# A change to a kernel

A Trainium2 kernel in Tile. Each change is traced through the code before it is run; then its result is given, and at the end why.

## The inputs

From the reference program:

~~~python
D_MODEL = 2048
BATCH = 1
SEQ = 256
DEPTH = 1
MIX_WIDTH = D_MODEL
RWKV_WIDTH = MIX_WIDTH // 2
RWKV_HEAD = 64
RWKV_HEADS = RWKV_WIDTH // RWKV_HEAD
DECAY_LORA = 64
AAA_LORA = 64
GATE_LORA = 160
RWKV_LN_EPS = 64e-5
ATT_WIDTH = MIX_WIDTH - RWKV_WIDTH
ATT_HEAD = 128
ATT_HEADS = ATT_WIDTH // ATT_HEAD
ATT_KV_HEADS = 2
IDX_HEADS = 16
IDX_HEAD = 64
TOPK_MAX = 256
Q_BLOCK = 128
ROPE_THETA = 500000.0
N_MEM = 256
CROSS_HEADS = 4
CROSS_HEAD = 128
D_FF = 4 * D_MODEL
NORM_EPS = 1e-5
RWKV_SPLITS = (RWKV_WIDTH, RWKV_WIDTH, RWKV_WIDTH, DECAY_LORA, AAA_LORA, GATE_LORA)
ATT_SPLITS = (ATT_WIDTH, ATT_KV_HEADS * ATT_HEAD, ATT_KV_HEADS * ATT_HEAD,
              IDX_HEADS * IDX_HEAD, IDX_HEAD, IDX_HEADS)
RWKV_COLS = sum(RWKV_SPLITS)
ATT_COLS = sum(ATT_SPLITS)
IN_COLS = RWKV_COLS + ATT_COLS
kernel_name = 'hybrid_rwkv7_dsa_block'
~~~

The reference program's inputs, by name, type and shape:

~~~text
x: float32 [1, 256, 2048]
mem: float32 [1, 256, 2048]
positions: int32 [1, 256]
norm_mix: float32 [1, 2048]
w_in: float32 [1, 2048, 6000]
rwkv_mu: float32 [1, 3360]
w_decay0: float32 [1, 1024]
w_decay_up: float32 [1, 64, 1024]
a0: float32 [1, 1024]
a_up: float32 [1, 64, 1024]
g_up: float32 [1, 160, 1024]
k_k: float32 [1, 1024]
k_a: float32 [1, 1024]
r_k: float32 [1, 16, 64]
lnx_w: float32 [1, 1024]
lnx_b: float32 [1, 1024]
w_mix_out: float32 [1, 2048, 2048]
norm_cross: float32 [1, 2048]
norm_mem: float32 [1, 2048]
w_q_cross: float32 [1, 2048, 512]
w_kv_cross: float32 [1, 2048, 1024]
w_o_cross: float32 [1, 512, 2048]
norm_mlp: float32 [1, 2048]
w_up: float32 [1, 2048, 8192]
w_down: float32 [1, 8192, 2048]
norm_final: float32 [2048]
~~~

## The kernel

This version passes the check below. Parts that the changes do not touch are left out, as marked.

~~~python
import math
from contextlib import ExitStack
import numpy as np
import concourse.bass as bass
import concourse.tile as tile
from concourse import mybir
# ... lines 7 to 12 stand in the diff
AX = mybir.AxisListType
PSUM = bass.MemoryType.PSUM
DRAM = bass.MemoryType.DRAM
P = 128
D = 2048
T = 256
NK = D // P
RW = 1024
HALF = 512
NG = 2
GJ = 4
C = 64
NCH = T // C
AH, AD, AKV = 8, 128, 2
IH, ID = 16, 64
NSEL = 64
CH = 4
# ... lines 30 to 49 left out
def _par_layout():
    off = 0
    for name, n in (("g_mix", NK), ("g_mem", NK), ("g_cross", NK), ("g_mlp", NK), ("mu", 27),
                    ("w0", 8), ("a0", 8), ("kk", 8), ("ka", 8), ("rk", 8), ("lw", 8), ("lb", 8),
                    ("ident", P), ("ones", P), ("gmask", P), ("scan", T), ("causal", P), ("freq", 16)):
        _PAR[name] = (off, n)
# ... lines 56 to 62 stand in the diff
def hybrid_block(ctx: ExitStack, tc: tile.TileContext, I, out, dbg=None):
    nc = tc.nc
    V, S, G, TE = nc.vector, nc.scalar, nc.gpsimd, nc.tensor
    const = ctx.enter_context(tc.tile_pool(name="const", bufs=1))
# ... lines 67 to 73 stand in the diff
            nc.sync.dma_start(dbg[name], ap)
    def s8(shape, name, dt=F32):
# ... lines 76 to 94 stand in the diff
        o, n = _PAR[name]
        if j is None:
            return par[:, o:o + n]
        return par[:, o + j:o + j + 1]
    ident, ones_b, gmask = pc("ident"), pc("ones"), pc("gmask")
    def stream(pack, i, n):
        raw = wpool.tile([P, 1024], F32, tag="raw", bufs=NRAW, name="raw")
        nc.sync.dma_start(raw[:, :n], pack[i][:, :n])
        hi = wpool.tile([P, 1024], F32R, tag="whi", bufs=NHL, name="whi")
# ... lines 104 to 107 left out
    def gemm(pack, ncol, kts, xt, blocks, nk=1, hook=None):
        nbank = 1 + max(b[3] for b in blocks)
        banks = [psg.tile([P, 512], F32, tag="g", name=f"gb{b}") for b in range(nbank)]
        for chunk, k in enumerate(range(0, kts, nk)):
            if hook and k in hook:
                hook[k]()
            n = min(nk, kts - k)
            hi, lo = stream(pack, chunk, n * ncol)
            for kind, col, w, bank, sel in blocks:
                for a in range(n):
# ... lines 118 to 124 stand in the diff
                        TE.matmul(o, wh, xh, start=st_, stop=False, skip_group_check=True)
                        TE.matmul(o, wh, xl, start=False, stop=False, skip_group_check=True)
                        TE.matmul(o, wl, xh, start=False, stop=last, skip_group_check=True)
                    else:
                        o = banks[bank][:, :w]
                        xh, xl = xh[:, sel * P:sel * P + P], xl[:, sel * P:sel * P + P]
# ... lines 131 to 157 stand in the diff
        u = const.tile([P, 2], F32, name=name + "u")
        V.tensor_reduce(v, ssp, axis=AX.X, op=ALU.add)
        V.tensor_scalar(v, v, 1.0 / D, EPS, op0=ALU.mult, op1=ALU.add)
        S.activation(u, v, AF.Sqrt)
        V.reciprocal(y, u)
        V.tensor_tensor(u, y, y, op=ALU.mult)
        V.tensor_tensor(u, u, v, op=ALU.mult)
        V.tensor_scalar(u, u, -0.5, 1.5, op0=ALU.mult, op1=ALU.add)
# ... lines 166 to 193 stand in the diff
    oka = const.tile([P, 8], F32, name="oka")
    lneps = const.tile([P, 1], F32, name="lneps")
    V.tensor_scalar(hw0, pc("w0"), 0.5, None, op0=ALU.mult)
    V.tensor_scalar(ha0, pc("a0"), 0.5, None, op0=ALU.mult)
# ... lines 198 to 201 left out
    nc.scalar.dma_start(lora, I["lora"])
    gup = s4([P, RW], "gup")
    nc.scalar.dma_start(gup, I["gup"][0:P])
    gup2 = s4([32, RW], "gup2")
    nc.scalar.dma_start(gup2, I["gup"][P:160])
    def shift_bank(bank, tiles):
# ... lines 208 to 227 stand in the diff
        for t_ in (sg, sg2):
            S.activation(t_, t_, AF.Tanh, scale=0.5)
            V.tensor_scalar(t_, t_, 0.5, 0.5, op0=ALU.mult, op1=ALU.add)
    def gates():
# ... lines 232 to 248 stand in the diff
                G.memset(vp[g][:, :, 0:C], 0.0)
                G.memset(vp[g][:, :, C + T:], 0.0)
                dst, base = vp[g][:, :, C:C + T], 16
            elif which == "k":
                kx[g] = s4([P, GJ, T], "kx")
                dst, base = kx[g], 8
            else:
                rx[g] = s4([P, GJ, T], "rx")
                dst, base = rx[g], 0
            for b in range(2):
                shift_bank(banks[hf * 2 + b],
                           [(P, base + g * GJ + b * 2 + h, dst[:, b * 2 + h, :]) for h in range(2)])
    st = {}
    c3 = lambda ap: ap.rearrange("p (c t) -> p c t", t=C)
    def rwkv_elem(g):
        AR = s8([P, NCH, GJ, 2, C], "AR")
        BK = s8([P, NCH, GJ, 2, C], "BK")
        bv = s4([P, GJ, T], "bv")
        PC = const.tile([P, NCH, GJ], F32, tag="PC", bufs=2, name="PC")
        st[g] = dict(AR=AR, BK=BK, bv=bv, PC=PC)
        for j in range(GJ):
# ... lines 270 to 307 stand in the diff
            S.activation(bv[:, j, :], bv[:, j, :], AF.Identity, bias=pc("lb", J))
            V.scalar_tensor_tensor(AR[:, :, j, 0, :], c3(k_), nkk[:, J:J + 1], Pp[:, :, 0:C],
                                   op0=ALU.mult, op1=ALU.mult)
            G.tensor_tensor(AR[:, :, j, 1, :], c3(r_), Pp[:, :, 1:], op=ALU.mult)
            G.tensor_tensor(a_, a_, Pi, op=ALU.mult)
            V.scalar_tensor_tensor(a_, k_, pc("kk", J), a_, op0=ALU.mult, op1=ALU.mult)
            for e in range(2):
# ... lines 315 to 328 stand in the diff
                              AR[half[e], c, j].rearrange("p a t -> p (a t)"), start=True, stop=True)
# ... lines 330 to 335 stand in the diff
                r = slice(32 * q, 32 * q + 32)
                G.tensor_copy(nd[r, 2 * i:2 * i + 2], Gm[i][r, :, e, :, 32 * b:32 * b + 32])
        ndd = dram.tile([4, NCH * GJ, 32, 32], F32, name=f"ndd{g}")
        for q in range(4):
            nc.sync.dma_start(ndd[q].rearrange("c s t -> s c t"),
                              nd[32 * q:32 * q + 32].rearrange("s c j t -> s (c j) t"))
        Nb = s4([64, 32, 32], "Nb")
# ... lines 343 to 349 stand in the diff
                                 BK[half[e], c + q // GJ, q % GJ].rearrange("p a t -> p (a t)"),
# ... lines 351 to 360 stand in the diff
            if w > 0:
# ... lines 362 to 367 stand in the diff
        ubd = Ub.rearrange("p s t -> p (s t)")
# ... lines 369 to 379 stand in the diff
        s["U"] = U
        for e in range(2):
            G.memset(U[64 * e + 32:64 * e + 64, :, 0:32], 0.0)
        for q in range(4):
# ... lines 384 to 395 stand in the diff
            for e in range(2):
                r1, r2 = rows[e]
                TE.matmul(p1[r2, q * 32:q * 32 + 32], Gm[c // 2][r1, c % 2, e, j, 32:64], ut[r1, q, :],
                          start=True, stop=True)
        for e in range(2):
            r2 = rows[e][1]
            V.tensor_copy(t1[r2].rearrange("p q t -> p (q t)"), p1[r2])
        for q in range(NCH * GJ):
            for e in range(2):
                r1, r2 = rows[e]
                TE.matmul(p2[r1, q * 32:q * 32 + 32], t1[r2, q, :], U[r2, q, 32:64],
                          start=True, stop=True)
# ... lines 408 to 413 stand in the diff
                G.tensor_copy(Gm[i][h, :, e, :, 0:C], AR[h, 2 * i:2 * i + 2, :, 0, :])
    def rwkv_state(g, yt):
        s = st[g]
        AR, Gms, bkt, X, U, PC, bv = (s[n] for n in ("AR", "Gm", "bkt", "X", "U", "PC", "bv"))
# ... lines 418 to 425 stand in the diff
        je = [(j, e) for j in range(GJ) for e in range(2)]
        for c in range(NCH):
            Gm = Gms[c // 2][:, c % 2]
            for e in range(2):
                if c == 0:
# ... lines 431 to 456 stand in the diff
                    V.tensor_tensor(Sn, src, Sp, op=ALU.add)
# ... lines 458 to 464 stand in the diff
                    TE.matmul(o, Sp[half[e], j, :], AR[half[e], c, j, 1, :], start=True, stop=False)
# ... lines 466 to 481 stand in the diff
            y3 = y.rearrange("p (j t) -> p j t", j=GJ)
            G.tensor_tensor(y3, y3, lwb[:, :, None].to_broadcast([P, GJ, C]), op=ALU.mult)
            ts_ = slice(c * C, c * C + C)
            G.tensor_tensor(y3, y3, bv[:, :, ts_], op=ALU.add)
# ... lines 486 to 491 stand in the diff
    def rope_tables():
        ang = const.tile([P, 2, 16], F32, name="ang")
        pf = const.tile([P, 2], F32, name="pf")
        V.tensor_copy(pf, pos_i)
        V.tensor_tensor(ang, pf[:, :, None].to_broadcast([P, 2, 16]),
                        pc("freq")[:, None, :].to_broadcast([P, 2, 16]), op=ALU.mult)
        magic = 12582912.0
        for w, shift in ((0, 0.25), (1, 0.0)):
            kq = const.tile([P, 2, 16], F32, name=f"kq{w}")
            r = const.tile([P, 2, 16], F32, name=f"rr{w}")
            V.tensor_scalar(kq, ang, 1.0 / TWO_PI, shift, op0=ALU.mult, op1=ALU.add)
            V.tensor_scalar(kq, kq, magic, None, op0=ALU.add)
            V.tensor_scalar(kq, kq, magic, None, op0=ALU.subtract)
            src = ang
            for part in PI_PARTS:
                V.scalar_tensor_tensor(r, kq, -part, src, op0=ALU.mult, op1=ALU.add)
                src = r
            if w == 0:
                V.tensor_scalar(r, r, math.pi / 2, None, op0=ALU.add)
            lim = 3.1415925
            V.tensor_scalar(r, r, lim, -lim, op0=ALU.min, op1=ALU.max)
            S.activation(sc[:, w], r, AF.Sin)
    att = {}
    def att_panel(i):
# ... lines 516 to 536 stand in the diff
            G.tensor_tensor(tv[3], x1, sn, op=ALU.mult)
            V.tensor_tensor(x1, tv[0], tv[1], op=ALU.subtract)
            V.tensor_tensor(x2, tv[2], tv[3], op=ALU.add)
# ... lines 540 to 580 stand in the diff
                    if h == 0:
                        V.tensor_scalar(acc[:, :n], rel[:, :n], w, None, op0=ALU.mult)
# ... lines 583 to 589 stand in the diff
                            fill=-1e30, base=0, channel_multiplier=1)
            for _ in range(NSEL // 8):
# ... lines 592 to 623 stand in the diff
                V.tensor_scalar(mx[:, 0:1], mx[:, 0:1], -scale, None, op0=ALU.mult)
                S.activation(sm[:, :n], sm[:, :n], AF.Exp, bias=mx[:, 0:1], scale=scale,
                             accum_out=mx[:, 1:2])
                V.reciprocal(mx[:, 1:2], mx[:, 1:2])
                V.tensor_scalar(sm[:, :n], sm[:, :n], mx[:, 1:2], None, op0=ALU.mult)
# ... lines 629 to 655 stand in the diff
        cv = s4([P, 2, 512], "cv")
        for b in range(2):
            V.tensor_tensor(ckT[:, 2 * b:2 * b + 2, :], banks[b].rearrange("p (n t) -> p n t", n=2),
                            rsm_bc[:, None, :].to_broadcast([P, 2, T]), op=ALU.mult)
# ... lines 660 to 688 stand in the diff
                q = pan * 2 + b
                dst = hres[q // 2][:, t, q % 2 * 512:q % 2 * 512 + 512]
# ... lines 691 to 708 stand in the diff
                        rsc_bc[:, None, :].to_broadcast([P, 2, T]), op=ALU.mult)
    oh = s4([P, CH, T], "coh", F32R)
# ... lines 711 to 770 stand in the diff
    nc.scalar.dma_start(gfin, bass.AP(tensor=I["gfin"].tensor, offset=I["gfin"].offset, ap=[[0, P], [1, D]]))
# ... lines 772 to 778 stand in the diff
def _chunks(w, nk=1):
    k, n = w.shape
    kt = k // P
    full = kt // nk * nk
    a = w[:full * P].reshape(full // nk, nk, P, n).transpose(0, 2, 1, 3).reshape(full // nk, P, nk * n)
# ... lines 784 to 790 left out
def _host(inputs):
    f = {k: np.asarray(v) for k, v in inputs.items()}
    A = {}
# ... lines 794 to 799 left out
    for i, pr in enumerate(RKV):
# ... lines 801 to 847 left out
def kernel(**inputs):
    import concourse.bacc as bacc
    from concourse.bass_utils import run_bass_kernel_spmd
    A = _host(inputs)
    nc = bacc.Bacc("TRN2", target_bir_lowering=False, num_devices=1)
    I = {k: nc.dram_tensor("in_" + k, a.shape, mybir.dt.from_np(a.dtype), kind="ExternalInput").ap()
# ... lines 854 to 859 left out
~~~

## The check

Each version is built for the chip and then run in the instruction-level simulator with its race detector on. The run must end, and the outputs must be finite and agree with the reference within bounds. A version can fail by a data race, a semaphore race, a deadlock, NaN or inf, wrong values, a read of memory that it has not written, or a refusal by the build. The simulator fills memory that was never written with NaN and refuses most reads of bytes that still belong to an earlier tile. Tile gives a tile its slot at its first write; tiles of one tag take their slots in the order in which the code first writes them, while other ready work may be reordered; a deadlock over slots is found when the kernel is built.

## Change 1, to the kernel above

~~~diff
--- before.py
+++ after.py
@@ -7,6 +7,7 @@
 from concourse._compat import with_exitstack
 F32 = mybir.dt.float32
 F32R = mybir.dt.float32r
+BF16 = mybir.dt.bfloat16
 I32 = mybir.dt.int32
 AF = mybir.ActivationFunctionType
 ALU = mybir.AluOpType
@@ -56,7 +57,7 @@
         off += n
     return off
 NPAR = _par_layout()
-N8, N4, N2, N1 = 12, 8, 6, 12
+N8, N4 = 12, 8
 NRAW, NHL = 4, 3
 RKV = ((("k", 0), ("r", 0)), (("v", 0),), (("k", 1), ("r", 1)), (("v", 1),))
 @with_exitstack
@@ -67,7 +68,7 @@
     wpool = ctx.enter_context(tc.tile_pool(name="wpool", bufs=1))
     sb = ctx.enter_context(tc.tile_pool(name="sb", bufs=1))
     psg = ctx.enter_context(tc.tile_pool(name="psg", bufs=4, space=PSUM))
-    pss = ctx.enter_context(tc.tile_pool(name="pss", bufs=4, space=PSUM))
+    pss = ctx.enter_context(tc.tile_pool(name="pss", bufs=2, space=PSUM))
     dram = ctx.enter_context(tc.tile_pool(name="dram", bufs=1, space=DRAM))
     def dump(name, ap):
         if dbg is not None and name in dbg:
@@ -76,19 +77,46 @@
         return sb.tile(shape, dt, tag="s8", bufs=N8, name=name)
     def s4(shape, name, dt=F32):
         return sb.tile(shape, dt, tag="s4", bufs=N4, name=name)
-    def s2(shape, name, dt=F32):
-        return sb.tile(shape, dt, tag="s2", bufs=N2, name=name)
-    def s1(shape, name, dt=F32):
-        return sb.tile(shape, dt, tag="s1", bufs=N1, name=name)
-    def small_ps(name="sps"):
-        t = pss.tile([P, 512], F32, tag="s", name=name)
-        return t
+    def tr1(shape, name, dt=F32):
+        return sb.tile(shape, dt, tag="r1", bufs=10, name=name)
+    def tr2(shape, name, dt=F32):
+        return sb.tile(shape, dt, tag="r2", bufs=2, name=name)
+    def td1(shape, name, dt=F32):
+        return sb.tile(shape, dt, tag="d1", bufs=6, name=name)
+    def td2(shape, name, dt=F32):
+        return sb.tile(shape, dt, tag="d2", bufs=2, name=name)
+    def psr(name):
+        return pss.tile([P, 512], F32, tag="r", bufs=2, name=name)
+    def psd(name):
+        return pss.tile([P, 512], F32, tag="d", bufs=2, name=name)
+    done, now = {}, [0.0]
+    def mark(key):
+        done[key] = now[0]
+    def run(*gens):
+        live = [[0.0, g, None] for g in gens]
+        while live:
+            ready = [e for e in live if e[2] is None or e[2] in done]
+            assert ready, [e[2] for e in live]
+            for e in ready:
+                if e[2] is not None:
+                    e[0] = max(e[0], done[e[2]])
+                    e[2] = None
+            e = min(ready, key=lambda e: e[0])
+            now[0] = e[0]
+            try:
+                r = next(e[1])
+            except StopIteration:
+                live.remove(e)
+                continue
+            if isinstance(r, str):
+                e[2] = r
+            else:
+                e[0] += r
     def load_half(name, key, q):
         t_ = s8([P, 2, 1024], f"{name}{q}")
         for t in range(2):
             nc.sync.dma_start(t_[:, t, :], I[key][t * P:(t + 1) * P, q * 1024:(q + 1) * 1024])
         return t_
-    x_tm = [load_half("x_tm", "x", q) for q in range(2)]
     par = const.tile([P, NPAR], F32, name="par")
     nc.scalar.dma_start(par, I["par"])
     def pc(name, j=None):
@@ -118,7 +146,7 @@
                     first, last = k + a == 0, k + a == kts - 1
                     c0 = a * ncol + col
                     wh, wl = hi[:, c0:c0 + w], lo[:, c0:c0 + w]
-                    xh, xl = xt[k + a]
+                    xh, xl = operand(xt, k + a)
                     if kind == "B":
                         o = banks[bank][:w, sel * T:sel * T + T]
                         st_ = first and sel == 0
@@ -131,27 +159,38 @@
                         TE.matmul(o, xh, wh, start=first, stop=False)
                         TE.matmul(o, xh, wl, start=False, stop=False)
                         TE.matmul(o, xl, wh, start=False, stop=last)
+            yield sum(b[2] if b[0] == "A" else T for b in blocks) * n * 3 * 0.000422
         return banks
+    def operand(xt, k):
+        if len(xt) > 2:
+            return xt[k]
+        h, l = xt[k // 8]
+        return h[:, k % 8, :], l[:, k % 8, :]
+    def now_(gen):
+        while True:
+            try:
+                next(gen)
+            except StopIteration as e:
+                return e.value
     def b_blocks(ms):
         return [("B", c, m, i // 2, i % 2) for i, (c, m) in enumerate(ms)]
     def a_blocks(n, w):
         return [("A", b * w, w, b * 2 + t, t) for b in range(n) for t in range(2)]
-    def transpose_in(src, gname, xt, k_lo, k_hi):
-        th = s8([P, 8, T], "xth", F32R)
-        tl = s8([P, 8, T], "xtl", F32R)
+    def transpose_in(src, gname, xt, k_lo, k_hi, src_k=0):
+        if k_lo % 8 == 0:
+            xt.append((s8([P, 8, T], "xth", F32R), s8([P, 8, T], "xtl", F32R)))
+        th, tl = xt[-1]
         for k in range(k_lo, k_hi, 2):
-            pt = small_ps("ptr")
+            pt = psd("ptr")
             for a in range(2):
                 for t in range(2):
-                    TE.transpose(pt[:, a * T + t * P:a * T + t * P + P],
-                                 src[(k + a) // 8][:, t, (k + a) % 8 * P:(k + a) % 8 * P + P], ident)
+                    TE.transpose(pt[:, a * T + t * P:a * T + t * P + P], src(t, k + a), ident)
             for a in range(2):
                 g = pc(gname, k + a)
                 pa = pt[:, a * T:a * T + T]
-                h, l = th[:, k + a - k_lo, :], tl[:, k + a - k_lo, :]
+                h, l = th[:, (k + a) % 8, :], tl[:, (k + a) % 8, :]
                 S.activation(h, pa, AF.Copy, scale=g)
                 V.scalar_tensor_tensor(l, pa, g, h.bitcast(F32), op0=ALU.mult, op1=ALU.subtract)
-                xt.append((h, l))
     def rs_from(ssp, name):
         v = const.tile([P, 2], F32, name=name + "v")
         y = const.tile([P, 2], F32, name=name + "y")
@@ -166,28 +205,26 @@
         V.tensor_tensor(y, y, u, op=ALU.mult)
         return y
     def rs_row(rs, name):
-        pt = small_ps("rsr")
+        pt = psd("rsr")
         for t in range(2):
             TE.transpose(pt[:, t * P:t * P + P], rs[:, t:t + 1].to_broadcast([P, P]), ident)
-        r = const.tile([P, T], F32, name=name)
+        r = const.tile([P, T], F32, tag="bc", bufs=2, name=name)
         V.tensor_copy(r, pt[:, :T])
         return r
     def sumsq(ap, acc):
-        scr = s2([P, 512], "scr")
+        scr = td1([P, 512], "scr", BF16)
         S.activation(scr, ap, AF.Square, accum_out=acc)
     def new_ssp(name):
         return const.tile([P, 2, 4], F32, name=name)
-    def sumsq_full(src, name):
-        ssp = new_ssp(name)
-        for t in range(2):
-            for q in range(4):
-                sumsq(src[q // 2][:, t, q % 2 * 512:q % 2 * 512 + 512], ssp[:, t, q:q + 1])
-        return ssp
     xt = []
-    transpose_in(x_tm, "g_mix", xt, 0, 8)
-    transpose_in(x_tm, "g_mix", xt, 8, 16)
-    rs_x = rs_from(sumsq_full(x_tm, "ssx"), "rsx")
-    rsx_bc = rs_row(rs_x, "rsx_bc")
+    ssx = new_ssp("ssx")
+    def x_quarter(q):
+        x_ = s8([P, 2, 512], "x_tm")
+        for t in range(2):
+            nc.sync.dma_start(x_[:, t, :], I["x"][t * P:(t + 1) * P, q * 512:(q + 1) * 512])
+        transpose_in(lambda t, k: x_[:, t, k % 4 * P:k % 4 * P + P], "g_mix", xt, 4 * q, 4 * q + 4)
+        for t in range(2):
+            sumsq(x_[:, t, :], ssx[:, t, q:q + 1])
     hw0 = const.tile([P, 8], F32, name="hw0")
     ha0 = const.tile([P, 8], F32, name="ha0")
     nkk = const.tile([P, 8], F32, name="nkk")
@@ -208,20 +245,25 @@
         n = len(tiles)
         m = max(t[0] for t in tiles)
         pt = sb.tile([P, 2, T + 1], F32, tag="pt", bufs=2, name="pt")
-        df = s2([P, 2, T], "df")
+        df = tr2([P, 2, T], "df")
         G.memset(pt[:m, :n, 0:1], 0.0)
         V.tensor_tensor(pt[:m, :n, 1:], bank[:m, :n * T].rearrange("p (n t) -> p n t", n=n),
-                        rsx_bc[:m, None, :].to_broadcast([m, n, T]), op=ALU.mult)
+                        nx["bc"][:m, None, :].to_broadcast([m, n, T]), op=ALU.mult)
         G.tensor_tensor(df[:m, :n], pt[:m, :n, :T], pt[:m, :n, 1:], op=ALU.subtract)
         for a, (mm, mu, o) in enumerate(tiles):
             V.scalar_tensor_tensor(o, df[:mm, a], pc("mu", mu)[:mm], pt[:mm, a, 1:],
                                    op0=ALU.mult, op1=ALU.add)
     lx = const.tile([P, T], F32, name="lx")
-    sg = s1([P, T], "sg")
-    sg2 = s1([32, T], "sg2")
-    gts = {}
+    sg = tr1([P, T], "sg")
+    sg2 = tr1([32, T], "sg2")
+    gts, nx = {}, {}
     def misc_panel():
-        banks = gemm(I["w_misc"], 288, NK, xt, b_blocks([(0, P), (P, P), (2 * P, 32)]), nk=3)
+        hook = {0: lambda: x_quarter(0)}
+        hook.update({k: (lambda q=q: x_quarter(q)) for q, k in ((1, 3), (2, 6), (3, 12))})
+        banks = yield from gemm(I["w_misc"], 288, NK, xt, b_blocks([(0, P), (P, P), (2 * P, 32)]), nk=3,
+                                hook=hook)
+        nx["rs"] = rs_from(ssx, "rsx")
+        nx["bc"] = rs_row(nx["rs"], "rsx_bc")
         shift_bank(banks[0], [(P, 24, lx), (P, 25, sg)])
         shift_bank(banks[1], [(32, 26, sg2)])
         S.activation(lx[0:64], lx[0:64], AF.Tanh)
@@ -232,17 +274,18 @@
         for g in range(NG):
             gts[g] = s4([P, GJ, T], "gt")
             for jj in range(0, GJ, 2):
-                gp = small_ps("gp")
+                gp = psr("gp")
                 for j in (jj, jj + 1):
                     J = g * GJ + j
                     o = gp[:, (j - jj) * T:(j - jj) * T + T]
                     TE.matmul(o, gup[:, J * P:J * P + P], sg, start=True, stop=False)
                     TE.matmul(o, gup2[:, J * P:J * P + P], sg2, start=False, stop=True)
                 S.activation(gts[g][:, jj:jj + 2, :].rearrange("p j t -> p (j t)"), gp, AF.Copy)
+                yield 1.7
     kx, rx, vp = {}, {}, {}
     def rkv_panel(i):
         n = len(RKV[i])
-        banks = gemm(I[f"w_rkv{i}"], n * 512, NK, xt, b_blocks([(b * P, P) for b in range(4 * n)]), nk=3 - n)
+        banks = yield from gemm(I[f"w_rkv{i}"], n * 512, NK, xt, b_blocks([(b * P, P) for b in range(4 * n)]), nk=3 - n)
         for hf, (which, g) in enumerate(RKV[i]):
             if which == "v":
                 vp[g] = s8([P, GJ, T + 2 * C], "vp")
@@ -270,38 +313,38 @@
             J = g * GJ + j
             k_, r_, v_ = kx[g][:, j, :], rx[g][:, j, :], vp[g][:, j, C:C + T]
             if j % 2 == 0:
-                zb = [small_ps("zw"), small_ps("za")]
+                zb = [psr("zw"), psr("za")]
                 for a in range(2):
                     for i in range(2):
                         h = slice(64 * i, 64 * i + 64)
                         TE.matmul(zb[i][:, a * T:a * T + T], lora[h, (J + a) * P:(J + a) * P + P], lx[h],
                                   start=True, stop=True)
             zw, za = (b_[:, (j % 2) * T:(j % 2) * T + T] for b_ in zb)
-            lw = s1([P, T], "lw")
+            lw = tr1([P, T], "lw")
             S.activation(lw, zw, AF.Tanh, bias=hw0[:, J:J + 1], scale=0.5)
             V.tensor_scalar(lw, lw, -0.5 * DEC, -0.5 * DEC, op0=ALU.mult, op1=ALU.add)
-            a_ = s1([P, T], "a_")
+            a_ = tr1([P, T], "a_")
             S.activation(a_, za, AF.Tanh, bias=ha0[:, J:J + 1], scale=0.5)
             V.tensor_scalar(a_, a_, 0.5, 0.5, op0=ALU.mult, op1=ALU.add)
-            cum = s1([P, T], "cum")
+            cum = tr1([P, T], "cum")
             V.tensor_tensor_scan(cum, pc("scan"), lw, 0.0, op0=ALU.mult, op1=ALU.add)
-            Pp = s1([P, NCH, C + 1], "Pp")
+            Pp = tr1([P, NCH, C + 1], "Pp")
             G.memset(Pp[:, :, 0:1], 1.0)
             S.activation(Pp[:, :, 1:], c3(cum), AF.Exp)
-            Pi = s1([P, T], "Pi")
+            Pi = tr1([P, T], "Pi")
             S.activation(Pi, cum, AF.Exp, scale=-1.0)
             G.tensor_copy(PC[:, :, j], Pp[:, :, C])
-            sq = s1([P, T], "sq")
+            sq = tr1([P, T], "sq")
             S.activation(sq, k_, AF.Square, scale=pc("kk", J))
-            kp = s1([P, T], "kp")
+            kp = tr1([P, T], "kp")
             V.tensor_scalar(kp, a_, pc("ka", J), oka[:, J:J + 1], op0=ALU.mult, op1=ALU.add)
             G.tensor_tensor(kp, kp, k_, op=ALU.mult)
-            rkk = s1([P, T], "rkk")
+            rkk = tr1([P, T], "rkk")
             V.scalar_tensor_tensor(rkk, r_, pc("rk", J), kp, op0=ALU.mult, op1=ALU.mult)
-            ss = small_ps("ss")
+            ss = psr("ss")
             TE.matmul(ss[:, :T], ones_b, sq, start=True, stop=True)
             TE.matmul(ss[:, T:], ones_b, rkk, start=True, stop=True)
-            inv = s1([P, T], "inv")
+            inv = tr1([P, T], "inv")
             V.tensor_scalar(inv, ss[:, :T], 1e-24, None, op0=ALU.max)
             V.reciprocal(inv, inv)
             V.tensor_tensor(bv[:, j, :], ss[:, T:], v_, op=ALU.mult)
@@ -315,14 +358,15 @@
                 h = slice(64 * e, 64 * e + 64)
                 V.tensor_tensor(BK[h, :, j, e, :], c3(a_)[h], c3(inv)[h], op=ALU.mult)
                 V.tensor_tensor(BK[h, :, j, 1 - e, :], c3(kp)[h], c3(Pi)[h], op=ALU.mult)
+            yield 7.0
     def rwkv_gram(g):
         s = st[g]
         AR, BK = s["AR"], s["BK"]
         Gm = [s8([P, 2, 2, GJ, P], f"Gm{i}") for i in range(2)]
-        nd = s2([P, NCH, GJ, 32], "nd")
+        nd = tr2([P, NCH, GJ, 32], "nd")
         half = [slice(0, 64), slice(64, 128)]
         for c in range(NCH):
-            pgs = [small_ps(f"pg{e}") for e in range(2)]
+            pgs = [psr(f"pg{e}") for e in range(2)]
             for j in range(GJ):
                 for e in range(2):
                     TE.matmul(pgs[e][:, j * P:j * P + P], BK[half[e], c, j].rearrange("p a t -> p (a t)"),
@@ -330,6 +374,7 @@
             for e in range(2):
                 V.tensor_tensor(Gm[c // 2][:, c % 2, e], pgs[e].rearrange("p (q t) -> p q t", t=P),
                                 gmask[:, None, :].to_broadcast([P, GJ, P]), op=ALU.mult)
+            yield 2.5
         for i in range(2):
             for q in range(4):
                 e, b = divmod(q, 2)
@@ -343,7 +388,7 @@
         nc.sync.dma_start(Nb.rearrange("p s t -> p (s t)"), ndd.rearrange("q c s t -> (q c) (s t)"))
         bkt = s8([P, 2, NCH, GJ, C], "bkt")
         for c in range(0, NCH, 2):
-            pbs = [small_ps(f"pb{e}") for e in range(2)]
+            pbs = [psr(f"pb{e}") for e in range(2)]
             for q in range(2 * GJ):
                 for e in range(2):
                     TE.transpose(pbs[e][:, q * C:q * C + C],
@@ -351,10 +396,11 @@
                                  ident[half[e], 64 * e:64 * e + 64])
             for e in range(2):
                 S.activation(bkt[:, e, c:c + 2].rearrange("p c j k -> p (c j k)"), pbs[e], AF.Copy)
+            yield 2.0
         X = s8([P, NCH, GJ, 2, C], "X")
         vpg = vp[g]
         for w in range(NCH + 1):
-            pv = small_ps("pv")
+            pv = psr("pv")
             for j in range(GJ):
                 TE.transpose(pv[:, j * P:j * P + P], vpg[:, j, w * C:w * C + P], ident)
             pv4 = pv.rearrange("p (j e v) -> p j e v", j=GJ, e=2)
@@ -362,6 +408,7 @@
                 S.activation(X[0:64, w - 1, :, 1, :], pv4[0:64, :, 1, :], AF.Copy)
             if w < NCH:
                 S.activation(X[64:128, w, :, 0, :], pv4[64:128, :, 0, :], AF.Copy)
+            yield 0.7
         s.update(Gm=Gm, bkt=bkt, X=X)
         Ub = s4([64, 32, 32], "Ub")
         V.tensor_copy(Ub, Nb)
@@ -369,11 +416,13 @@
         V.memset(bass.AP(tensor=ubd.tensor, offset=ubd.offset, ap=[list(ubd.ap[0]), [33, 32]]), 1.0)
         for j in range(1, 31):
             n = 31 - j
-            tmp = s1([64, 256], "tmp")
+            tmp = tr1([64, 256], "tmp")
             tv = tmp[:, :j * n].rearrange("p (s t) -> p s t", t=n)
             V.tensor_tensor(tv, Ub[:, 0:j, j:j + 1].to_broadcast([64, j, n]),
                             Nb[:, j:j + 1, j + 1:32].to_broadcast([64, j, n]), op=ALU.mult)
             V.tensor_tensor(Ub[:, 0:j, j + 1:32], Ub[:, 0:j, j + 1:32], tv, op=ALU.add)
+            if j % 4 == 0:
+                yield 2.0
         ubs = dram.tile([4, NCH * GJ, 32, 32], F32, name=f"ubs{g}")
         nc.sync.dma_start(ubs.rearrange("q c s t -> (q c) (s t)"), ubd)
         U = s4([P, NCH * GJ, C], "U")
@@ -384,12 +433,13 @@
             b = q % 2
             r = slice(32 * q, 32 * q + 32)
             nc.sync.dma_start(U[r, :, 32 * b:32 * b + 32], ubs[q].rearrange("c s t -> s c t"))
-        ut = s2([P, NCH * GJ, 32], "ut")
+        yield 8.0
+        ut = tr2([P, NCH * GJ, 32], "ut")
         for e in range(2):
             r = slice(64 * e, 64 * e + 32)
             V.transpose(ut[r], U[r, :, 0:32])
-        p1, p2 = small_ps("p1"), small_ps("p2")
-        t1 = s2([P, NCH * GJ, 32], "t1")
+        p1, p2 = psr("p1"), psr("p2")
+        t1 = tr2([P, NCH * GJ, 32], "t1")
         rows = [(slice(64 * e, 64 * e + 32), slice(64 * e + 32, 64 * e + 64)) for e in range(2)]
         for q in range(NCH * GJ):
             c, j = divmod(q, GJ)
@@ -408,6 +458,7 @@
         for e in range(2):
             r1 = rows[e][0]
             V.tensor_copy(U[r1, :, 32:64], p2[r1].rearrange("p (q t) -> p q t", t=32))
+        yield 3.0
         for i in range(2):
             for e in range(2):
                 h = slice(64 * e, 64 * e + 64)
@@ -418,8 +469,7 @@
         gt = gts[g]
         yh = s4([P, GJ, T], "yh", F32R)
         yl = s4([P, GJ, T], "yl", F32R)
-        for j in range(GJ):
-            yt.append((yh[:, j, :], yl[:, j, :]))
+        yt.append((yh, yl))
         Sp = None
         half = [slice(0, 64), slice(64, 128)]
         lwb = pc("lw")[:, g * GJ:g * GJ + GJ]
@@ -431,26 +481,28 @@
                     G.memset(X[half[e], 0, :, e, :], 0.0)
                 else:
                     V.tensor_copy(X[half[e], c, :, e, :], Sp[half[e]])
-            pr = small_ps("pr")
+            pr = psr("pr")
             for j, e in je:
                 TE.matmul(pr[half[e], j * C:j * C + C], Gm[:, e, j, 0:C], X[:, c, j, e, :],
                           start=True, stop=True)
-            rhs = s1([P, GJ, C], "rhs")
+            yield 1.5
+            rhs = tr1([P, GJ, C], "rhs")
             V.tensor_copy(rhs.rearrange("p j v -> p (j v)"), pr[:, :GJ * C])
-            pa = small_ps("pa")
+            pa = psr("pa")
             for j, e in je:
                 TE.matmul(pa[half[e], j * C:j * C + C], U[half[e], c * GJ + j, :], rhs[half[e], j, :],
                           start=True, stop=True)
             for e in range(2):
                 V.tensor_copy(X[half[e], c, :, e, :],
                               pa[half[e], :GJ * C].rearrange("p (j v) -> p j v", j=GJ))
+            yield 2.5
             Sn = None
             if c < NCH - 1:
-                pst = small_ps("pst")
+                pst = psr("pst")
                 for j, e in je:
                     TE.matmul(pst[half[e], j * C:j * C + C], bkt[:, e, c, j, :], X[:, c, j, e, :],
                               start=True, stop=True)
-                Sn = s1([P, GJ, C], "Sn")
+                Sn = tr1([P, GJ, C], "Sn")
                 src = pst[:, :GJ * C].rearrange("p (j v) -> p j v", j=GJ)
                 pcb = PC[:, c, :, None].to_broadcast([P, GJ, C])
                 if Sp is not None:
@@ -458,7 +510,8 @@
                     V.tensor_tensor(Sn, Sn, pcb, op=ALU.mult)
                 else:
                     V.tensor_tensor(Sn, src, pcb, op=ALU.mult)
-            py = small_ps("py")
+            yield 2.5
+            py = psr("py")
             for j, e in je:
                 o = py[half[e], j * C:j * C + C]
                 if Sp is not None:
@@ -466,16 +519,17 @@
                 TE.matmul(o, X[:, c, j, e, :], Gm[:, e, j, C:2 * C], start=Sp is None, stop=True)
             Sp = Sn
             n = GJ * C
-            y = s1([P, n], "y")
+            y = tr1([P, n], "y")
             S.activation(y, py[:, :n], AF.Copy)
-            pm = small_ps("pm")
+            pm = psr("pm")
             TE.matmul(pm[:, :n], ones_b, y, start=True, stop=True)
             V.scalar_tensor_tensor(y, pm[:, :n], -1.0 / C, y, op0=ALU.mult, op1=ALU.add)
-            sq = s1([P, n], "ysq")
+            yield 2.5
+            sq = tr1([P, n], "ysq")
             S.activation(sq, y, AF.Square)
-            pvv = small_ps("pvv")
+            pvv = psr("pvv")
             TE.matmul(pvv[:, :n], ones_b, sq, start=True, stop=True)
-            sd = s1([P, n], "ysd")
+            sd = tr1([P, n], "ysd")
             S.activation(sd, pvv[:, :n], AF.Sqrt, bias=lneps, scale=1.0 / C)
             V.reciprocal(sd, sd)
             V.tensor_tensor(y, y, sd, op=ALU.mult)
@@ -486,6 +540,7 @@
             V.tensor_tensor(y3, y3, gt[:, :, ts_], op=ALU.mult)
             S.activation(yh[:, :, ts_], y3, AF.Copy)
             V.tensor_tensor(yl[:, :, ts_], y3, yh[:, :, ts_].bitcast(F32), op=ALU.subtract)
+            yield 3.0
     pos_i = const.tile([P, 2], I32, name="pos_i")
     nc.scalar.dma_start(pos_i, I["pos"].rearrange("(t p) -> p t", p=P))
     sc = const.tile([P, 2, 2, 16], F32, name="sc")
@@ -516,21 +571,22 @@
         name, w = (("qi", 512), ("kv", 296), ("q", 512))[i]
         dst = s8([P, 2, 2 * w], "p_" + name)
         att[name] = dst
-        banks = gemm(I[f"w_att{i}"], 2 * w, NK, xt, a_blocks(2, w))
+        banks = yield from gemm(I[f"w_att{i}"], 2 * w, NK, xt, a_blocks(2, w))
         for b in range(2):
             for t in range(2):
                 o, src = dst[:, t, b * w:(b + 1) * w], banks[b * 2 + t][:, :w]
                 if t == 0:
-                    S.activation(o, src, AF.Copy, scale=rs_x[:, t:t + 1])
+                    S.activation(o, src, AF.Copy, scale=nx["rs"][:, t:t + 1])
                 else:
-                    V.tensor_scalar(o, src, rs_x[:, t:t + 1], None, op0=ALU.mult)
+                    V.tensor_scalar(o, src, nx["rs"][:, t:t + 1], None, op0=ALU.mult)
     def rope(blk, nh, hd, half, step):
         for t in range(2):
             b = blk[:, t].rearrange("p (h d) -> p h d", d=hd)
             x1, x2 = b[:, :, 0:half], b[:, :, half:2 * half]
             cs = sc[:, 0, t, 0:16:step][:, None, :].to_broadcast([P, nh, half])
             sn = sc[:, 1, t, 0:16:step][:, None, :].to_broadcast([P, nh, half])
-            tv = [s1([P, nh, half], f"rt{i}") for i in range(4)]
+            tv = [sb.tile([P, 128], F32, tag="rt", bufs=4, name=f"rt{i}")[:, :nh * half].rearrange(
+                "p (h d) -> p h d", d=half) for i in range(4)]
             V.tensor_tensor(tv[0], x1, cs, op=ALU.mult)
             G.tensor_tensor(tv[1], x2, sn, op=ALU.mult)
             V.tensor_tensor(tv[2], x2, cs, op=ALU.mult)
@@ -540,41 +596,43 @@
     def tr(dst, srcs):
         for h in range(0, len(srcs), 2):
             m = min(2, len(srcs) - h)
-            pt = small_ps("ptd")
+            pt = psd("ptd")
             for a in range(m):
                 for t in range(2):
                     TE.transpose(pt[:, a * T + t * P:a * T + t * P + P], srcs[h + a][:, t, :], ident)
             S.activation(dst[:, h:h + m, :].rearrange("p h t -> p (h t)"), pt[:, :m * T], AF.Copy)
+            yield 1.0
     def dsa_qi():
         rope(att["qi"], IH, ID, 8, 2)
+        yield 3.0
         att["qiT"] = s8([P, IH // 2, T], "qiT")
-        tr(att["qiT"], [att["qi"][:, :, i * P:i * P + P] for i in range(IH // 2)])
+        yield from tr(att["qiT"], [att["qi"][:, :, i * P:i * P + P] for i in range(IH // 2)])
     def dsa_kv():
         pk = att["kv"]
         rope(pk[:, :, 0:256], AKV, AD, 16, 1)
         rope(pk[:, :, 512:576], 1, ID, 8, 2)
-        ki2 = s1([P, 2, 2, ID], "ki2")
+        ki2 = td1([P, 2, 2, ID], "ki2")
         for a in range(2):
             G.tensor_copy(ki2[:, :, a, :], pk[:, :, 512:576])
         wi = const.tile([P, 2, IH], F32, name="wi")
         V.tensor_scalar(wi, pk[:, :, 576:592], IH ** -0.5 * ID ** -0.5, None, op0=ALU.mult)
         kT = s4([P, 3, T], "kT")
-        tr(kT, [pk[:, :, i * P:i * P + P] for i in range(2)] + [ki2.rearrange("p t a d -> p t (a d)")])
+        yield from tr(kT, [pk[:, :, i * P:i * P + P] for i in range(2)] + [ki2.rearrange("p t a d -> p t (a d)")])
         qiT = att["qiT"]
         neg = []
         for t in range(2):
             n = (t + 1) * P
             per = 512 // n
-            acc = s1([P, T], "acc")
+            acc = td1([P, T], "acc")
             order = [h for g in range(0, IH, 2 * per) for q in range(2) for h in range(g + q, g + 2 * per, 2)]
             for h0 in range(0, IH, per):
                 hs = order[h0:h0 + per]
-                ps = small_ps("psi")
+                ps = psd("psi")
                 for a, h in enumerate(hs):
                     r = slice(64 * (h % 2), 64 * (h % 2) + 64)
                     TE.matmul(ps[:, a * n:a * n + n], qiT[r, h // 2, t * P:t * P + P], kT[r, 2, :n],
                               start=True, stop=True)
-                rel = s2([P, 512], "rel")
+                rel = td2([P, 512], "rel")
                 S.activation(rel, ps, AF.Relu)
                 for a, h in enumerate(hs):
                     w = wi[:, t, h:h + 1]
@@ -583,7 +641,8 @@
                     else:
                         V.scalar_tensor_tensor(acc[:, :n], rel[:, a * n:a * n + n], w, acc[:, :n],
                                                op0=ALU.mult, op1=ALU.add)
-            wk = s1([P, T], "wk")
+                yield 1.3
+            wk = td1([P, T], "wk")
             if t:
                 G.tensor_copy(wk[:, :P], acc[:, :P])
             G.affine_select(wk[:, t * P:n], acc[:, t * P:n], pattern=[[-1, P]], compare_op=ALU.is_ge,
@@ -592,32 +651,32 @@
                 m8 = const.tile([P, 8], F32, tag="m8", bufs=2, name="m8")
                 V.max(m8, wk[:, :n])
                 V.match_replace(wk[:, :n], m8, wk[:, :n], -3e38)
-            ng = s1([P, T], "ng")
+            ng = td1([P, T], "ng")
             V.tensor_scalar(ng[:, :n], wk[:, :n], -2e30, None, op0=ALU.is_lt)
             V.tensor_tensor(ng[:, t * P:n], ng[:, t * P:n], pc("causal"), op=ALU.mult)
             V.tensor_scalar(ng[:, :n], ng[:, :n], 1.0, 1e30, op0=ALU.subtract, op1=ALU.mult)
             neg.append(ng)
+            yield 6.0
         att.update(neg=neg, kT=kT)
     def dsa_att(yt):
         yh = s8([P, AH, T], "oh", F32R)
         yl = s8([P, AH, T], "ol", F32R)
-        for h in range(AH):
-            yt.append((yh[:, h, :], yl[:, h, :]))
+        yt.append((yh, yl))
         neg, kT, pk = att["neg"], att["kT"], att["kv"]
         rope(att["q"], AH, AD, 16, 1)
         qT = s8([P, AH, T], "qT")
-        tr(qT, [att["q"][:, :, i * P:i * P + P] for i in range(AH)])
+        yield from tr(qT, [att["q"][:, :, i * P:i * P + P] for i in range(AH)])
         scale = AD ** -0.5
         for h in range(AH):
             kv = h // (AH // AKV)
-            pT = small_ps("pTp")
-            ps = small_ps("psq")
+            pT = psd("pTp")
+            ps = psd("psq")
             os_ = [ps[:, 0:P], ps[:, P:P + T]]
             for t in range(2):
                 TE.matmul(os_[t], qT[:, h, t * P:t * P + P], kT[:, kv, :(t + 1) * P], start=True, stop=True)
             for t in range(2):
                 n = (t + 1) * P
-                sm = s1([P, T], "sm")
+                sm = td1([P, T], "sm")
                 mx = const.tile([P, 2], F32, tag="mx", bufs=4, name="mx")
                 V.tensor_tensor(sm[:, :n], os_[t], neg[t][:, :n], op=ALU.add)
                 V.tensor_reduce(mx[:, 0:1], sm[:, :n], axis=AX.X, op=ALU.max)
@@ -629,27 +688,28 @@
                 TE.transpose(pT[:, t * P:t * P + P], sm[:, 0:P], ident)
                 if t:
                     TE.transpose(pT[:, T:T + P], sm[:, P:T], ident)
-            pr = s2([P, 384], "prT")
+            pr = td2([P, 384], "prT")
             S.activation(pr, pT[:, :384], AF.Copy)
-            po = small_ps("po")
+            po = psd("po")
             vv = pk[:, :, 256 + kv * P:256 + kv * P + P]
             TE.matmul(po[:, :T], vv[:, 0], pr[:, :T], start=True, stop=False, skip_group_check=True)
             TE.matmul(po[:, P:T], vv[:, 1], pr[:, T:], start=False, stop=True, skip_group_check=True)
             S.activation(yh[:, h, :], po[:, :T], AF.Copy)
             V.tensor_tensor(yl[:, h, :], po[:, :T], yh[:, h, :].bitcast(F32), op=ALU.subtract)
+            yield 5.0
     ck = {}
     def mem_kv():
         ssp = new_ssp("ssm")
         mt = []
         def half(q):
             m_ = load_half("mem_tm", "mem", q)
-            transpose_in([m_, m_], "g_mem", mt, 8 * q, 8 * q + 8)
+            transpose_in(lambda t, k: m_[:, t, k % 8 * P:k % 8 * P + P], "g_mem", mt, 8 * q, 8 * q + 8)
             for t in range(2):
                 for i in range(2):
                     sumsq(m_[:, t, i * 512:i * 512 + 512], ssp[:, t, 2 * q + i:2 * q + i + 1])
         blocks = b_blocks([(i * P, P) for i in range(4)]) + [("A", 512, 512, 2 + t, t) for t in range(2)]
         half(0)
-        banks = gemm(I["w_kv"], 1024, NK, mt, blocks, hook={8: lambda: half(1)})
+        banks = yield from gemm(I["w_kv"], 1024, NK, mt, blocks, hook={6: lambda: half(1)})
         rs_m = rs_from(ssp, "rsm")
         rsm_bc = rs_row(rs_m, "rsm_bc")
         ckT = s4([P, CH, T], "ckT")
@@ -660,29 +720,39 @@
         for t in range(2):
             S.activation(cv[:, t, :], banks[2 + t], AF.Copy, scale=rs_m[:, t:t + 1])
         ck.update(k=ckT, v=cv)
-    rope_tables()
     yr, ya = [], []
-    misc_panel()
-    rkv_panel(0)
-    gates()
-    rkv_panel(1)
-    rwkv_elem(0)
-    att_panel(1)
-    rwkv_gram(0)
-    att_panel(0)
-    rwkv_state(0, yr)
-    rkv_panel(2)
-    dsa_qi()
-    rkv_panel(3)
-    rwkv_elem(1)
-    dsa_kv()
-    att_panel(2)
-    rwkv_gram(1)
-    rwkv_state(1, yr)
-    dsa_att(ya)
-    mem_kv()
-    ckT, cv = ck["k"], ck["v"]
-    hres = [load_half("hres", "x", q) for q in range(2)]
+    def g_stream():
+        yield from misc_panel()
+        yield from rkv_panel(0)
+        yield from gates()
+        yield from rkv_panel(1)
+        mark("r0")
+        rope_tables()
+        yield from att_panel(1)
+        mark("kv")
+        yield from att_panel(0)
+        mark("qi")
+        yield from rkv_panel(2)
+        yield from rkv_panel(3)
+        mark("r1")
+        yield from att_panel(2)
+        mark("q")
+        yield from mem_kv()
+        yield from mix_att()
+    def r_stream():
+        for g in range(NG):
+            yield f"r{g}"
+            yield from rwkv_elem(g)
+            yield from rwkv_gram(g)
+            yield from rwkv_state(g, yr)
+    def d_stream():
+        yield "qi"
+        yield from dsa_qi()
+        yield from dsa_kv()
+        yield "q"
+        yield from dsa_att(ya)
+        mark("ya")
+    hres = []
     def add_res(banks, pan, ssp=None):
         for b in range(2):
             for t in range(2):
@@ -691,18 +761,26 @@
                 V.tensor_tensor(dst, dst, banks[b * 2 + t], op=ALU.add)
                 if ssp is not None:
                     sumsq(dst, ssp[:, t, q:q + 1])
-    for pan in range(2):
-        add_res(gemm(I[f"w_mixa{pan}"], 1024, 8, ya, a_blocks(2, 512)), pan)
+    def mix_att():
+        yield "ya"
+        hres.extend(load_half("hres", "x", q) for q in range(2))
+        for pan in range(2):
+            add_res((yield from gemm(I[f"w_mixa{pan}"], 1024, 8, ya, a_blocks(2, 512))), pan)
+    def h_blk(t, k):
+        return hres[k // 8][:, t, k % 8 * P:k % 8 * P + P]
+    run(g_stream(), r_stream(), d_stream())
+    yr4 = [tuple(a[:, j, :] for a in y) for y in yr for j in range(GJ)]
+    ckT, cv = ck["k"], ck["v"]
     ssp1 = new_ssp("ssp1")
     ct = []
     for pan in range(2):
-        add_res(gemm(I[f"w_mixr{pan}"], 1024, 8, yr, a_blocks(2, 512)), pan, ssp1)
-        transpose_in(hres, "g_cross", ct, pan * 8, pan * 8 + 8)
+        add_res(now_(gemm(I[f"w_mixr{pan}"], 1024, 8, yr4, a_blocks(2, 512))), pan, ssp1)
+        transpose_in(h_blk, "g_cross", ct, pan * 8, pan * 8 + 8)
     for t in range(2):
         dump(f"h1_{t}", hres[t])
+    banks = now_(gemm(I["w_q"], 512, NK, ct, b_blocks([(i * P, P) for i in range(4)]), nk=2))
     rs_c = rs_from(ssp1, "rsc")
     rsc_bc = rs_row(rs_c, "rsc_bc")
-    banks = gemm(I["w_q"], 512, NK, ct, b_blocks([(i * P, P) for i in range(4)]), nk=2)
     cqT = s4([P, CH, T], "cqT")
     for b in range(2):
         V.tensor_tensor(cqT[:, 2 * b:2 * b + 2, :], banks[b].rearrange("p (n t) -> p n t", n=2),
@@ -711,60 +789,60 @@
     ol = s4([P, CH, T], "col", F32R)
     cscale = 128 ** -0.5
     for h in range(CH):
-        ps = small_ps("psc")
+        ps = psr("psc")
         for t in range(2):
             TE.matmul(ps[:, t * T:t * T + T], cqT[:, h, t * P:t * P + P], ckT[:, h, :],
                       start=True, stop=True)
         mx = const.tile([P, 4], F32, tag="cmx", bufs=2, name="cmx")
         V.tensor_reduce(mx[:, 0:2], ps.rearrange("p (t n) -> p t n", t=2), axis=AX.X, op=ALU.max)
         V.tensor_scalar(mx[:, 0:2], mx[:, 0:2], -cscale, None, op0=ALU.mult)
-        pr = s2([P, 2, T], "cpr")
+        pr = tr2([P, 2, T], "cpr")
         for t in range(2):
             S.activation(pr[:, t], ps[:, t * T:t * T + T], AF.Exp, bias=mx[:, t:t + 1], scale=cscale,
                          accum_out=mx[:, 2 + t:3 + t])
         V.reciprocal(mx[:, 2:4], mx[:, 2:4])
         for t in range(2):
             V.tensor_scalar(pr[:, t], pr[:, t], mx[:, 2 + t:3 + t], None, op0=ALU.mult)
-        pT = small_ps("pcT")
+        pT = psd("pcT")
         for m in range(2):
             for t in range(2):
                 TE.transpose(pT[:, m * T + t * P:m * T + t * P + P], pr[:, t, m * P:m * P + P], ident)
-        prT = s2([P, 512], "cprT")
+        prT = td2([P, 512], "cprT")
         S.activation(prT, pT, AF.Copy)
-        po = small_ps("pco")
+        po = psr("pco")
         for m in range(2):
             TE.matmul(po[:, :T], cv[:, m, h * P:h * P + P], prT[:, m * T:m * T + T],
                       start=m == 0, stop=m == 1)
         S.activation(oh[:, h, :], po[:, :T], AF.Copy)
         V.tensor_tensor(ol[:, h, :], po[:, :T], oh[:, h, :].bitcast(F32), op=ALU.subtract)
-    ot_ = [(oh[:, h, :], ol[:, h, :]) for h in range(CH)]
+    ot_ = [(oh, ol)]
     ssp2 = new_ssp("ssp2")
     ft = []
     for pan in range(2):
-        add_res(gemm(I[f"w_o{pan}"], 1024, CH, ot_, a_blocks(2, 512)), pan, ssp2)
-        transpose_in(hres, "g_mlp", ft, pan * 8, pan * 8 + 8)
+        add_res(now_(gemm(I[f"w_o{pan}"], 1024, CH, ot_, a_blocks(2, 512))), pan, ssp2)
+        transpose_in(h_blk, "g_mlp", ft, pan * 8, pan * 8 + 8)
     for t in range(2):
         dump(f"h2_{t}", hres[t])
-    rs_f = rs_from(ssp2, "rsf")
-    rsf_bc = rs_row(rs_f, "rsf_bc")
     ssp3 = new_ssp("ssp3")
     ngrp = DFF // MLP_G
     for grp in range(ngrp):
-        bk = gemm(I["w_up"][grp], 1024, NK, ft, b_blocks([(i * P, P) for i in range(8)]))
+        bk = now_(gemm(I["w_up"][grp], 1024, NK, ft, b_blocks([(i * P, P) for i in range(8)])))
+        if grp == 0:
+            rs_f = rs_from(ssp2, "rsf")
+            rsf_bc = rs_row(rs_f, "rsf_bc")
         uh = s8([P, 8, T], "uh", F32R)
         ul = s8([P, 8, T], "ul", F32R)
         for b in range(4):
-            u = s2([P, 2, T], "u")
+            u = tr2([P, 2, T], "u")
             V.scalar_tensor_tensor(u, bk[b].rearrange("p (n t) -> p n t", n=2), 0.0,
                                    rsf_bc[:, None, :].to_broadcast([P, 2, T]), op0=ALU.max, op1=ALU.mult)
-            u2 = s2([P, 2, T], "u2")
+            u2 = td2([P, 2, T], "u2")
             S.activation(u2, u, AF.Square)
             ks = slice(2 * b, 2 * b + 2)
             S.activation(uh[:, ks], u2, AF.Copy)
             V.tensor_tensor(ul[:, ks], u2, uh[:, ks].bitcast(F32), op=ALU.subtract)
-        ut_ = [(uh[:, i, :], ul[:, i, :]) for i in range(8)]
         for pan in range(2):
-            dn = gemm(I["w_dn"][grp * 2 + pan], 1024, 8, ut_, a_blocks(2, 512))
+            dn = now_(gemm(I["w_dn"][grp * 2 + pan], 1024, 8, [(uh, ul)], a_blocks(2, 512)))
             add_res(dn, pan, ssp3 if grp == ngrp - 1 else None)
     rs_o = rs_from(ssp3, "rso")
     gfin = s8([P, D], "gfin")
@@ -772,7 +850,7 @@
     for q in range(4):
         for t in range(2):
             qs = slice(q * 512, q * 512 + 512)
-            ot = s2([P, 512], "ot")
+            ot = td2([P, 512], "ot")
             V.scalar_tensor_tensor(ot, hres[q // 2][:, t, q % 2 * 512:q % 2 * 512 + 512], rs_o[:, t:t + 1], gfin[:, qs],
                                    op0=ALU.mult, op1=ALU.mult)
             nc.sync.dma_start(out[t * P:(t + 1) * P, qs], ot)
~~~

### Trace

1. The hunks, in the diff's order.
- `BF16` is added. `N2, N1` go, and `N8, N4 = 12, 8` stay.
- `pss` goes from 4 bufs under tag `s` to tag `r` with 2 and tag `d` with 2.
- `s2`/`s1` become `tr1` (r1, 10), `tr2` (r2, 2), `td1` (d1, 6), `td2` (d2, 2). `run`, `mark`, `yield` are new. The early `x_tm` load goes.
- `gemm` becomes a generator. `operand`, `now_` and a new `transpose_in` writing into `xth`/`xtl` (s8) arrive.
- `rs_row` uses tag `bc` (2) in const. The `sumsq` scratch is bf16.
- `x_quarter` runs from hooks of `misc_panel`. `nx` holds `rs` and `bc`.
- `gates`, `rwkv_elem`, `rwkv_gram`, `rwkv_state` take tag `r` banks and `tr1`/`tr2` tiles.
- `att_panel`, `rope` (tag `rt`, 4), `tr`, `dsa_*` take tag `d`. The `mem_kv` hook moves from 8 to 6.
- Three streams replace the flat call list. `mix_att`, `h_blk`, `yr4` are new.
- Cross attention and the MLP take the new tags. `rs_from` calls move behind gemms. `ot` goes to `td2`.

2. PSUM total. `psg` has 4 banks of [P, 512] fp32, which is 2 KiB each. Tags `r` and `d` add 2 + 2, giving 8. The Trainium skill's PSUM page gives 8 banks per partition, so it fits exactly.

3. Does `misc_panel` read `xt` before it is written? With nk=3, k goes 0, 3, 6, 9, 12, 15. Quarter 0 writes k 0-3 before the chunk 0-2. Quarter 1 at k=3 writes 4-7 before 3-5. Quarter 2 at 6 writes 8-11 before 6-8, and 9-11 needs nothing more. Quarter 3 at 12 writes 12-15. `if k_lo % 8 == 0` appends at quarters 0 and 2; the others take `xt[-1]`. Every read has an earlier writer, and `lambda q=q` binds each index.

4. `operand` with each list. `xt`, `mt`, `ct`, `ft` reach two pairs, so `xt[k // 8]` holds; `mt` gets its second pair at k=6, before k=8. `ya`, `ot_` and `[(uh, ul)]` hold one pair with k below 8. `yr4` has 2 x 4 = 8 tuples, so `len(xt) > 2` returns `xt[k]`; the 4-wide `yh` is never indexed by `k % 8`. Correct.

5. Do names exist before use across streams? r_stream waits on `"r0"`, marked after `rkv_panel(1)`; by then `kx[0]`, `rx[0]`, `vp[0]`, `gts` and `lx` are written. d_stream waits on `"qi"`, marked after both kv and qi panels. `dsa_att` waits on `"q"`, and `mix_att` waits on `"ya"`. `"r1"` follows panels 2 and 3. The Python assertion over `ready` has no circular wait among these keys. `rsx_bc` became `nx["bc"]`, set before the first `shift_bank`.

6. SBUF size. The old s2 and s1 tags held 6 x 2 KiB and 12 x about 1 KiB. The new ones hold r1 10, r2 2 x 2, d1 6, d2 2 x 2, rt 4 x 0.5, about 26 KiB against about 24.5. The per-name `rs_row` tiles shrink into two shared ones. Growth is small.

7. The bf16 scratch. `S.activation(scr, ap, AF.Square, accum_out=acc)` writes bf16 to SBUF and the sum into fp32 `ssp`. The table page says the accumulator adds the fp32 results, and `scr` is never read. That is legal.

8. Tag `r` in `rwkv_elem`. At j=0, `zb = [psr("zw"), psr("za")]` takes both banks. The matmuls write for a=0 and a=1, and `zw, za = (b_[:, (j % 2) * T:...])` show that j=1 reads the second halves. Neither bank is finished with until j=1's two Tanh activations. Still at j=0 comes `ss = psr("ss")`, with `TE.matmul(ss[:, :T], ones_b, sq, ...)`. That is a third tile of a tag with 2 slots; the old `small_ps` had 4.

9. Can j=1's reads run early and free a bank for `ss`? They need no data from `ss`: `zw` is complete and `hw0` is ready. Their outputs are `lw = tr1(...)` and `a_ = tr1(...)`, of tag `r1`. At j=0 the first writes in `r1` run lw, a_, cum, Pp, Pi, sq, kp, rkk, inv: nine tiles. The j=1 `lw` is the tenth, so by count alone a slot of the 10 could exist.

10. The order inside `r1` decides. Tiles of one tag are first written in code order, so j=1's `lw` comes after j=0's `inv`. The first write of `inv` is `V.tensor_scalar(inv, ss[:, :T], 1e-24, ...)`, which reads `ss`. The chain is: `ss` needs a slot of `zw` or `za`; those end with j=1's Tanh reads; these first-write `lw` and `a_` of j=1; those follow `inv`; `inv` needs `ss`. It closes on itself.

11. Could another tile break the ring? Tag `r` is used elsewhere only by `gates` (done before `"r0"`) and later parts of the same stream. Tag `d` banks are separate. `yield 7.0` only changes emission order between streams; j=1 is still emitted after `inv` of j=0. So the ring stands at g=0, j=0 for any interleaving.

12. Remaining uses of two-slot tags. `rwkv_gram` takes `pgs` as a pair and evacuates it with DVE before the next c; `pbs` likewise; `p1`, `p2` are two with no third. `rwkv_state` uses `pr`, `pa`, `pst`, `py`, `pm`, `pvv` each finished in turn. In `dsa_att`, `psq` is first-written, then `pTp`; `po` waits only for `psq`, whose readers are already emitted. `ut` and `t1` fill r2 with no third tile between them. Cross attention holds `psc` and `pco`. None of these repeats the ring.

13. Forecast. Indexing, naming and marks hold. The fault is the slot ring in the first `rwkv_elem` iteration, independent of timing, and a slot deadlock is found while the kernel is built, before any value or race could appear. The residual doubt is whether the scheduler would let j=1's `lw` overtake `inv`; the order rule for one tag says it does not.

Verdict before the run: it deadlocks (chance of passing: 8 in 100).

### Result

The version deadlocked.

~~~text
DeadlockException: Deadlock detected!
Tile pt_3307 (needed by I-3309, InstMemset from kernel.py::249) is waiting for a slot of tag 'pt' (without tag= or offset=, a tile's tag is its name) of pool 'sb' (bufs=2); all of that tag's slots are held by pt_3292, pt_3299.
Tile ss_1297 (needed by I-1298, InstMatmult from kernel.py::345) is waiting for a slot of tag 'r' of pool 'pss' (bufs=2); all of that tag's slots are held by za_1271, zw_1270.
Tile gb0_1705 (needed by I-1715, InstMatmult from kernel.py::159) is waiting for a slot of tag 'g' of pool 'psg' (bufs=4); all of that tag's slots are held by gb0_1244, gb1_1245, gb2_1246, gb3_1247.
Tile whi_1792 (needed by I-1794, InstActivation from kernel.py::133) is waiting for a slot of tag 'whi' (without tag= or offset=, a tile's tag is its name) of pool 'wpool' (bufs=3); all of that tag's slots are held by whi_1711, whi_1729, whi_1762.
Tile raw_1949 (needed by I-1950, InstDMACopy from kernel.py::130) is waiting for a slot of tag 'raw' (without tag= or offset=, a tile's tag is its name) of pool 'wpool' (bufs=4); all of that tag's slots are held by raw_1790, raw_1820, raw_1850, raw_1904.
If the tiles on a line above must be live at the same time, raise bufs= for their tag or give some of them another tag.
  line 934, in kernel: with tile.TileContext(nc) as tc:
~~~

## Trying a fix

Steps 8 to 10 found it: `ss_1297`, needed by I-1298, waits for tag `r` (bufs=2), held by `za_1271` and `zw_1270`. The repair must give `ss` a slot outside that pair; tag `d` keeps both row tiles' outputs in separate banks.

~~~diff
--- before.py
+++ after.py
@@ -342,5 +342,5 @@
             rkk = tr1([P, T], "rkk")
             V.scalar_tensor_tensor(rkk, r_, pc("rk", J), kp, op0=ALU.mult, op1=ALU.mult)
-            ss = psr("ss")
+            ss = psd("ss")
             TE.matmul(ss[:, :T], ones_b, sq, start=True, stop=True)
             TE.matmul(ss[:, T:], ones_b, rkk, start=True, stop=True)
~~~

With `ss` in tag `d`, `inv` no longer waits for `zw` or `za`, so the second Tanh pair can follow. PSUM stays at 8 banks, and `ss` is read out before its `yield`. By the yields, neither `rwkv_elem` overlaps the d stream's bank use. The remaining risk is a hidden wait on `s8` or `s4`: `mem_kv` and `rkv_panel(2)` need more slots than are free until `rwkv_state` ends, which should resolve. Chance of passing: 77 in 100.

The patched version passed the check.

The patched version passes, so the ring is gone and no hidden wait on `s8` or `s4` deadlocked the build; it was not run on a chip. The pass does not confirm the forecast's counts of slots. The patch cures the fault and gives up the separation of the streams' banks for `ss`, which now queues among tag `d`. By the same reasoning, allocating `zw` and `za` for each j within `r` would also break the ring, though that was not run; so "The repair must give `ss` a slot outside that pair" is too strict.

## Why change 1 failed

The deciding rule is the check's statement that tiles of one tag are first written in code order, which keeps the odd `lw` behind the even `inv`. In the passing kernel `pss` had four slots of one tag, enough for `zw`, `za` and `ss` together. The message's other waits are likely knock-on: the patch leaves their tags alone, and the patched version passes.

On a chip. The build stops while the instructions are being ordered, so no program exists and nothing reaches a chip.

The trace in hindsight. The verdict is right. Step 10 decides by the first-write order, which holds; the message confirms the holders but does not print the `r1` link.
Step 11 is false in "used elsewhere only by `gates` (done before `"r0"`) and later parts of the same stream": cross attention, after `run`, also calls `psr("psc")` and `psr("pco")`. The ring does not depend on it. Step 1 is false in listing `att_panel` and `rope` under "take tag `d`": `att_panel` uses `psg` banks through `gemm`, and `rope` takes only `rt` tiles. Step 12 is wrong in a detail where "`pbs` likewise" implies DVE: `pbs` is evacuated by `S.activation`, still before the next c.
The patched version settles that, with this ring gone, the other two-slot tags, the marks and the memory total get through the check.

To carry over. When a tag is cut to fewer slots, count at each first write in it the earlier tiles of that tag whose last use, read or write, comes in that same instruction or later in the code, including banks filled for two iterations at once. Where no slot is left, check whether those late uses wait in turn for the blocked tile: through data, through a slot, or because they first-write tiles that must follow, in their own tag, one that depends on the blocked tile.
